# A change to a kernel

A Trainium2 kernel in raw Bass. Each change is traced through the code before it is run; then its result is given, and at the end why.

## The inputs

From the reference program:

~~~python
D_MODEL = 1024
BATCH = 1
SEQ = 256
DEPTH = 2
PLE_DIM = 256
EPS = 1e-6
CHUNK = 64
ROPE_THETA = 10000.0
RET_HEADS = 4
RET_DK = 128
RET_DV = 256
RET_QK = RET_HEADS * RET_DK
RET_V = RET_HEADS * RET_DV
GDN_HEADS = 8
GDN_DK = 128
GDN_DV = 128
GDN_QK = GDN_HEADS * GDN_DK
GDN_V = GDN_HEADS * GDN_DV
GDN_CONV_DIM = 2 * GDN_QK + GDN_V
CONV_WIDTH = 4
D_FF = 2816
N_EXPERTS = 8
TOP_K = 2
D_FF_EXPERT = 1408
N_DENSE = (DEPTH + 1) // 2
N_MOE = DEPTH // 2
OFF_RQ = RET_QK
OFF_RK = OFF_RQ + RET_QK
OFF_RV = OFF_RK + RET_V
OFF_RG = OFF_RV + RET_V
OFF_GQKV = OFF_RG + GDN_CONV_DIM
OFF_GZ = OFF_GQKV + GDN_V
OFF_GA = OFF_GZ + GDN_HEADS
OFF_GB = OFF_GA + GDN_HEADS
OFF_MG_RET = OFF_GB + D_MODEL
D_IN = OFF_MG_RET + D_MODEL
SPLIT_IDX = (OFF_RQ, OFF_RK, OFF_RV, OFF_RG, OFF_GQKV, OFF_GZ, OFF_GA, OFF_GB, OFF_MG_RET)
N_MIXERS = 2
N_A_LAYERS = (DEPTH + 1) // 2
N_B_LAYERS = DEPTH // 2
HG_EXPAND = 128
HG_HEADS = D_MODEL // HG_EXPAND
HG_KDIM = HG_EXPAND
HG_CHUNK = 32
def setup_inputs(seed=0):
    out = dict(first_inputs(seed))
    for name, value in second_inputs(seed + 1).items():
        if name != "x":
            out[name + "_2"] = value
    return out
def setup_inputs(seed=0):
    import zlib
    import numpy as np
    out = dict(_drawn_inputs(seed))
    spreads = {}
    factors = {'norm_ple': 8.0}
    for name, (base, spread) in spreads.items():
        noise = np.random.default_rng([zlib.crc32(name.encode()), seed]).standard_normal(out[name].shape)
        drawn = base * np.exp(spread * noise) if base else spread * noise
        out[name] = jnp.asarray(drawn.astype(out[name].dtype))
    for name, factor in factors.items():
        out[name] = (out[name] * factor).astype(out[name].dtype)
    return out
~~~

## The kernel

This version passes the check below. Parts that the changes do not touch are left out, as marked.

~~~python
from contextlib import ExitStack
import numpy as np
import concourse.bass as bass
from concourse import mybir
F32 = mybir.dt.float32
U32 = mybir.dt.uint32
I32 = mybir.dt.int32
ALU = mybir.AluOpType
ACT = mybir.ActivationFunctionType
AX = mybir.AxisListType.X
P = 128
T = 256
TT = T // P
# ... lines 14 to 19 left out
HALF = 4
# ... lines 21 to 23 left out
GROUPS = (4, 4, 3)
# ... lines 25 to 57 left out
    half = 64
# ... lines 59 to 77 left out
def host_layout(x):
# ... lines 79 to 84 left out
    for l in range(DEPTH):
# ... lines 86 to 91 left out
        b[f"alog{l}"] = np.broadcast_to(x["a_log"][l][None, :], (P, GH))
        b[f"dtb{l}"] = np.broadcast_to(x["dt_bias"][l][None, :], (P, GH))
# ... lines 94 to 101 left out
def build(nc, columns, ins, out, unit_freed):
    ctx = ExitStack()
    with ctx:
        def sb(name, shape, dt=F32):
            return ctx.enter_context(nc.sbuf_tensor(name, shape, dt))
        sems = []
        def sem(name):
            sems.append(ctx.enter_context(nc.semaphore(name)))
            return sems[-1]
        NCOL, NFIRST = ins["small"].shape[1], columns["first"][0]
# ... lines 112 to 120 left out
        def col(name, a=0, b=None):
            o, w = columns[name]
            return small[:, o + a:o + (w if b is None else b)]
        def area(k0, n, **shape):
            v = work[:, int(k0 * 1024):int(k0 * 1024) + n]
            return v
        ident, ones = col("ident"), col("mI", P, T)
        triu = col("mI", 0, P)
        triu_ones = col("mI", 0, T)
        eps, mhalf, mean = col("eps"), col("mhalf"), col("mean")
        used = [0]
        def small_tile(n):
            used[0] += n
            assert used[0] <= 660
            return tiny[:, used[0] - n:used[0]]
        ssum, msq, rstd, rstd2 = small_tile(2), small_tile(2), small_tile(2), small_tile(2)
        gsq = small_tile(2 * KT).rearrange("p (k j) -> p k j", j=2)
        hsum, hms, hrs = small_tile(16), small_tile(16), small_tile(16)
        bst, bag, brs = small_tile(12), small_tile(4), small_tile(2)
        gcol, beta = small_tile(16), small_tile(16)
        gx, gab, gab2 = small_tile(16), small_tile(16), small_tile(16)
        gcn, nea = small_tile(16), small_tile(8)
        gates, lg8, sel8 = (small_tile(16) for _ in range(3))
        nm1, e8, es = small_tile(2), small_tile(16), small_tile(2)
        mod = small_tile(48)
        gmix, gmix2, grow, grow2 = small_tile(8), small_tile(8), small_tile(8), small_tile(8)
        lbe, lbr, lbs, oml = small_tile(8), small_tile(8), small_tile(8), small_tile(8)
        small_in, rest_in, x_in, pos_in = sem("small_in"), sem("rest_in"), sem("x_in"), sem("pos_in")
        crow_in = sem("crow_in")
        slab_in = [sem(f"slab_in{i}") for i in range(R)]
        slab_used = sem("slab_used")
        psum_full = sem("psum_full")
        act_step, dve_step, pool_step = sem("act_step"), sem("dve_step"), sem("pool_step")
        h_new, u_raw, plg_raw, rb_out = sem("h_new"), sem("u_raw"), sem("plg_raw"), sem("rb_out")
        sq_done, sq_sum, ms_done, rstd_done = sem("sq_done"), sem("sq_sum"), sem("ms_done"), sem("rstd_done")
        diag_done, y_part = sem("diag_done"), sem("y_part")
        u_ready, u_mul, u_shift = sem("u_ready"), sem("u_mul"), sem("u_shift")
        nat_ready, t_by_dve, t_by_act = sem("nat_ready"), sem("t_by_dve"), sem("t_by_act")
        rope_in, rope_cos, rope_out = sem("rope_in"), sem("rope_cos"), sem("rope_out")
        rope_tab = sem("rope_tab")
        ret_v, ret_g, ret_s, ret_var, ret_rs = (sem(n) for n in ("ret_v", "ret_g", "ret_s", "ret_var", "ret_rs"))
        conv_in, conv_acc, conv_out, gz_out = sem("conv_in"), sem("conv_acc"), sem("conv_out"), sem("gz_out")
        ab_x, ab_abs, ab_soft, ab_bc, g_ready = sem("ab_x"), sem("ab_abs"), sem("ab_soft"), sem("ab_bc"), sem("g_ready")
        sq_out, nrm_root, qk_norm = sem("sq_out"), sem("nrm_root"), sem("qk_norm")
        v_beta, dec_arg, dec_exp, dec_mask, kb_out, a_out = (
            sem(n) for n in ("v_beta", "dec_arg", "dec_exp", "dec_mask", "kb_out", "a_out"))
# ... lines 167 to 172 stand in the diff
            sem(n) for n in ("rows_out", "pick_act", "pick_dve", "put_act", "put_dve", "rows_act", "rows_dve", "put_done"))
        pk_pick, pk_silu, pk_mul, pk_turn = sem("pk_pick"), sem("pk_silu"), sem("pk_mul"), sem("pk_turn")
        pk_half, slab_late = sem("pk_half"), [sem(f"slab_late{i}") for i in range(R)]
        cond_out, mod_out, y_out = sem("cond_out"), sem("mod_out"), sem("y_out")
        ada_in, ada_sum = [sem(f"ada_in{i}") for i in range(4)], sem("ada_sum")
        hg_q, hg_f, hg_lb, hg_ff, hg_ln, hg_b, hg_exp, hg_mul, hg_nat, hg_a, hg_s, hg_lo = (
            sem(n) for n in ("hg_q", "hg_f", "hg_lb", "hg_ff", "hg_ln", "hg_b", "hg_exp", "hg_mul", "hg_nat", "hg_a", "hg_s", "hg_lo"))
        at_v, at_s, at_p, at_t, at_o, at_lse, at_lo, at_part = (
            sem(n) for n in ("at_v", "at_s", "at_p", "at_t", "at_o", "at_lse", "at_lo", "at_part"))
        y_zero, gate_row, ple_out, plg_out, hg_v, hg_gt, tab_sin = (
            sem(n) for n in ("y_zero", "gate_row", "ple_out", "plg_out", "hg_v", "hg_gt", "tab_sin"))
        up_phase, snap_out, quad_out, w_sum, t_sum = (
            sem(n) for n in ("up_phase", "snap_out", "quad_out", "w_sum", "t_sum"))
        gsq_done, rms_ln, rms_done = sem("gsq_done"), sem("rms_ln"), sem("rms_done")
        down_phase, d_tok, d_sum, y_copy, y_mix, y_new = (
            sem(n) for n in ("down_phase", "d_tok", "d_sum", "y_copy", "y_mix", "y_new"))
        q_phase, q_snap, q_sum, q_out, tq_ready = (
            sem(n) for n in ("q_phase", "q_snap", "q_sum", "q_out", "tq_ready"))
        out_done = sem("out_done")
        block = ctx.enter_context(nc.Block())
        T_ORDER = []
        S_ORDER = []
        for l in range(DEPTH):
            T_ORDER += [f"oret{l}", f"ogdn{l}"]
            S_ORDER += [f"mix{l}", f"ffn{l}", f"ple{l}"]
        S_ORDER += ["final"]
        for l in range(DEPTH):
            T_ORDER += [f"so{l}"]
            S_ORDER += [f"smix{l}", f"spost{l}", f"sffn{l}", f"spostf{l}"]
        COLUMN_ORDER = ["ffn1", "final", "smix0"]
        RMS_ORDER = [n for n in S_ORDER if n not in COLUMN_ORDER]
        RAW_ORDER = ["mix0", "ple0", "mix1", "ffn1", "ple1"]
        U_ORDER = ["mix0", "ffn0", "ple0", "mix1", "ffn1", "ple1"]
        H_ORDER = ["mix0", "ffn0", "ple0", "mix1", "ffn1", "ple1", "final", "smix0", "sffn0", "smix1", "sffn1"]
        def turned(name):
            return T_ORDER.index(name) + 1
        slabs = []
        def slab_list():
            def wide(name, w, k0, n, c0, c):
                slabs.append((name, w[k0:k0 + n * P, c0:c0 + c].rearrange("(k p) c -> p k c", p=P), n, c))
            def linear(name, w, c0, width, kt=KT):
                for j in range(width // 512):
                    for half in range(kt // 4):
                        wide(name, w, half * 512, 4, c0 + j * 512, 512)
            def quad(name, w, c0):
                for j, half in ((1, 1), (0, 0), (1, 0), (0, 1)):
# ... lines 219 to 332 left out
        def tick(s_, by=1):
            ticks[id(s_)] = ticks.get(id(s_), 0) + by
            last[0] = (s_, ticks[id(s_)])
            if s_ is psum_full:
                full_at[current[0]] = last[0]
            return s_
# ... lines 339 to 350 left out
        def full(eng, name):
            eng.wait_ge(*full_at[name])
            return ps[slot_of[name]]
        def free(name):
            freed_now[name] = (name_of[id(last[0][0])], last[0][1])
# ... lines 356 to 359 left out
        def dstep(dve, i_):
            steps["dve"] += 1
            i_.then_inc(tick(dve_step), 1)
            dve.wait_ge(dve_step, steps["dve"])
# ... lines 364 to 377 left out
        def linear_t(pe, slab, unit, src=uT, first=None, early=False, between=None, ready=None):
            acc = take_unit(pe, unit)
            for half in range(2):
# ... lines 381 to 383 left out
                for m in range(4):
                    mm = linear_t_tile(pe, acc, w, half, m, src, first if m == 0 else None)
# ... lines 386 to 392 left out
        def linear_t_tile(pe, acc, w, half, m, src, first=None):
            for k in range(4):
                if first is not None:
                    u_wait(pe, first, half * 4 + k)
                mm = pe.matmul(acc[:, m * T:(m + 1) * T], w[:, k, m * P:(m + 1) * P],
                               src[:, half * 4 + k, :], start=(half == 0 and k == 0 and m % 2 == 0),
                               stop=(half == 1 and k == 3), skip_group_check=True)
            return mm
        def linear_n(pe, slab, unit, src=uT, halves=2):
            acc = take_unit(pe, unit)
            for half in range(halves):
                w = take_slab(pe, slab)
                for t in range(TT):
                    for k in range(4):
                        mm = pe.matmul(acc[:, t * 512:(t + 1) * 512], src[:, half * 4 + k, t * P:(t + 1) * P],
# ... lines 408 to 418 left out
        def token_blocks(src):
            return [[src[:, 4 * a:4 * a + 4, t * P:(t + 1) * P] for t in range(TT)] for a in range(2)]
# ... lines 421 to 423 left out
        def quad_phases_pe(pe, slab, natural, src=uT, sums=tq, sums_ready=None, first=None, s1=None, before_last=None,
# ... lines 425 to 436 left out
            (B11, B12), (B21, B22) = token_blocks(src)
# ... lines 438 to 536 left out
        def quad_add_dve(dve, slab, which, snaps, dst):
# ... lines 538 to 544 left out
            elif dst.shape[1] == KT:
# ... lines 546 to 571 left out
        def token_quad_dve(dve, name, src=uT, sums=tq):
            (B11, B12), (B21, B22) = token_blocks(src)
# ... lines 574 to 605 left out
        def sq_act(act, name, i, src):
            a, b = PARTS[i]
            act.activation(flat8(squares(name))[:, a * T:b * T], src, ACT.Square).then_inc(tick(sq_done), 1)
        def sq_block_act(act, name, i, src):
            act.activation(block_of(squares(name), i), block_of(src, i), ACT.Square).then_inc(tick(sq_done), 1)
# ... lines 611 to 677 left out
        def root_of_act(act, name):
# ... lines 679 to 681 left out
            act.activation(rbs, rbs, ACT.Exp, scale=-0.5).then_inc(tick(rms_done), 1)
# ... lines 683 to 697 left out
        def turn_pe(pe, name, src):
            pe.wait_ge(nat_ready, T_ORDER.index(name) + 1)
            for half in range(2):
                acc = take_unit(pe, f"t{half}{name}")
                for k in range(4):
                    for t in range(TT):
                        a = (half * 4 + k) * P
                        mm = pe.transpose(acc[:, k * T + t * P:k * T + (t + 1) * P], src[:, t, a:a + P], ident)
                mm.then_inc(tick(psum_full), 1)
        def turn_half_pe(pe, name, src, half):
            acc = take_unit(pe, f"t{half}{name}")
            for k in range(4):
                for t in range(TT):
                    a = (half * 4 + k) * P
                    mm = pe.transpose(acc[:, k * T + t * P:k * T + (t + 1) * P], src[:, t, a:a + P], ident)
            mm.then_inc(tick(psum_full), 1)
        def halves_pe(pe, name, src, lo_ready, lo_n, slab, unit, dst, early=False):
            pe.wait_ge(lo_ready, lo_n)
            turn_half_pe(pe, name, src, 0)
# ... lines 717 to 729 left out
            pe.wait_ge(nat_ready, turned(name))
            turn_half_pe(pe, name, src, 1)
# ... lines 732 to 736 left out
        def turn_lo_act(act, name, dst, gain):
            acc = full(act, f"t0{name}")
            for k in range(4):
                i_ = act.activation(dst[:, k, :], acc[:, k * T:(k + 1) * T], ACT.Identity, scale=gain[:, k:k + 1])
# ... lines 741 to 759 left out
        def turn_act(act, name, dst, gain, shift=None, same=False):
            unit = f"t1{name}"
            acc = full(act, unit)
            for k in range(4):
                g = gain[:, 0:1] if same else gain[:, 4 + k:5 + k]
                b = 0.0 if shift is None else shift[:, 4 + k:5 + k]
                i_ = act.activation(dst[:, 4 + k, :], acc[:, k * T:(k + 1) * T], ACT.Identity, bias=b, scale=g)
# ... lines 767 to 826 left out
        def rope_pool(pool, n, dst, cos, ready=None):
            pool.wait_ge(*((rope_in, n + 1) if ready is None else ready))
            pool.tensor_tensor(dst.rearrange("p (a t) -> p a t", a=4), rope_x[n % 2].rearrange("p (a t) -> p a t", a=4),
                               cos.unsqueeze(1).broadcast_to([P, 4, T]), ALU.mult).then_inc(tick(rope_cos), 1)
        def rope_dve(dve, n, dst, sin, half, scale=None, ready=None):
# ... lines 832 to 834 left out
            for a in (0, half):
                b = half - a
                i_ = dve.tensor_tensor(rope_tmp[a:a + half].rearrange("p (a t) -> p a t", a=4),
                                       rope_x[n % 2][b:b + half].rearrange("p (a t) -> p a t", a=4),
                                       sin[b:b + half].unsqueeze(1).broadcast_to([half, 4, T]), ALU.mult)
# ... lines 840 to 842 left out
            if scale is not None:
                dstep(dve, i_)
                d4 = dst.rearrange("p (a t) -> p a t", a=4)
                i_ = dve.tensor_tensor(d4, d4, scale.unsqueeze(1).broadcast_to([P, 4, T]), ALU.mult)
# ... lines 847 to 851 left out
        o_gdn = area(6, 2048).rearrange("p (t d) -> p t d", t=TT)
# ... lines 853 to 873 left out
        hsqr = area(19, 1024)
# ... lines 875 to 923 left out
        def mixer_tail_pe(pe, l):
# ... lines 925 to 966 left out
            halves_pe(pe, f"ogdn{l}", o_gdn, gdn_lo, l + 1, f"brgdn{l}", f"brgdn{l}", oT)
# ... lines 968 to 972 left out
        def beside_pe(pe, l, i):
# ... lines 974 to 976 left out
            src = oT if name == "brret" else uT
# ... lines 978 to 984 left out
            mm = linear_t_tile(pe, ps[slot_of[unit]], beside_slab[0], part, m, src)
# ... lines 986 to 988 left out
        def solve_pe(pe, l, half):
            def spread(n):
                i = l * GH + n
                pe.wait_ge(ab_bc, i + 1)
                acc = take_unit(pe, f"sp{l}{n}")
                b = bc[n % 2]
                pe.matmul(acc[:, 0:T], b[:, 0, :], triu_ones, start=True, stop=False)
                pe.matmul(acc[:, P:T], b[:, 1, :], triu, start=False, stop=True)
                pe.matmul(acc[:, 512:640], b[:, 2, :], ident, start=True, stop=True)
                pe.matmul(acc[:, 640:768], b[:, 3, :], ident, start=True, stop=True).then_inc(tick(psum_full), 1)
# ... lines 999 to 1009 left out
            h0 = half * HALF
            spread(h0)
            for n in range(h0, h0 + HALF):
                if n + 1 < h0 + HALF:
                    spread(n + 1)
                gram(n)
                for i in range(2):
                    beside_pe(pe, l, 24 * half + 2 * (n - h0) + i)
# ... lines 1018 to 1046 left out
            for i in range(HALF):
                mm = pe.matmul(acc[:, i * P:(i + 1) * P], XT[:, i, :], vb[:, 0, (h0 + i) * P:(h0 + i + 1) * P],
# ... lines 1049 to 1052 left out
            for i in range(HALF):
# ... lines 1054 to 1057 left out
            for i in range(HALF):
                mm = pe.matmul(acc[:, i * P:(i + 1) * P], XT[:, HALF + i, :], vb[:, 1, (h0 + i) * P:(h0 + i + 1) * P],
# ... lines 1060 to 1063 left out
            for i in range(HALF):
# ... lines 1065 to 1070 left out
        def mixer_act(act, l):
# ... lines 1072 to 1096 left out
            conv_tap_act(act, l, 2, gk)
            conv_tap_act(act, l, 3, gk)
            quad_snaps(act, gv, conv_snaps, ("P4", "P1"))
            root_act(act, l, 1)
            conv_silu(act, l, 2)
            square_act(act, l, 2)
            quad_snaps(act, gv, conv_snaps, ("P5", "P6"))
            root_act(act, l, 2)
            conv_silu(act, l, 3)
            square_act(act, l, 3)
            conv_tap_act(act, l, 4, gv)
            conv_tap_act(act, l, 5, gv)
            quad_snaps(act, gz, conv_snaps, ("P4",))
            act.activation(nea, col(f"alog{l}"), ACT.Exp).then_inc(tick(ab_abs), 1)
            quad_snaps(act, gz, conv_snaps, ("P1",))
            conv_silu(act, l, 4)
            act.wait_ge(ab_x, l + 1)
            astep(act, act.activation(gab, gx, ACT.Abs))
            astep(act, act.activation(gab2, gab, ACT.Exp, scale=-1.0))
            act.activation(gab, gab2, ACT.Ln, bias=1.0).then_inc(tick(ab_soft), 1)
            acc = full(act, f"ab{l}")
            act.activation(gbeta[:, :, 2:4], acc[:, 0:32].rearrange("p (t c) -> p c t", t=TT)[:, 8:16, :], ACT.Sigmoid).then_inc(tick(ab_soft), 1)
            quad_snaps(act, gz, conv_snaps, ("P5", "P6"))
            root_act(act, l, 3)
            conv_silu(act, l, 5)
            quad_done(act, gz)
            act.activation(o_gdn, o_gdn, ACT.Silu).then_inc(tick(gz_out), 1)
            turn_act(act, f"oret{l}", oT, col(f"ret_gn{l}"))
            for half in range(2):
                s = 2 * l + half
                for n in range(half * HALF, half * HALF + HALF):
                    i = l * GH + n
                    act.wait_ge(dec_arg, i + 1)
                    act.activation(dec[n % 2], dec[n % 2], ACT.Exp).then_inc(tick(dec_exp), 1)
                if half == 0:
                    merge_gate_act(act, l, "ret", 0)
                for lev in range(1, 7):
                    unit = f"m{lev}{l}{half}"
                    i_ = act.activation(MS.rearrange("p n c -> p (n c)"), full(act, unit)[:, :], ACT.Copy)
                    i_.then_inc(tick(m_out), 1)
                    free(unit)
                    if half == 1 and lev == 2:
                        merge_gate_act(act, l, "gdn", 0)
                merge_gate_act(act, l, ("ret", "gdn")[half], 1)
                for j, u in enumerate((U1, U2)):
                    unit = f"u{j + 1}{l}{half}"
# ... lines 1143 to 1149 stand in the diff
            acc = full(act, unit)
            if br == "ret" and j == 1:
                act.wait_ge(merged_out, 4 * l + 1)
            act.activation(sg[2 * (br == "gdn") + j], acc[:, :], ACT.Sigmoid).then_inc(tick(sig_out), 1)
            free(unit)
        def last_tap_act(act, l, j, src):
            w = col(f"conv{l}")
            for a in range(4):
                i_ = act.activation(cacc[j % 2][:, a, :], src[:, a, :], ACT.Copy,
                                    scale=w[:, (4 * j + a) * 4 + 3:(4 * j + a) * 4 + 4])
            return i_
        def conv_tap_act(act, l, j, slab):
            n = 6 * l + j
            if j >= 2:
                act.wait_ge(conv_acc, n - 1)
                act.wait_ge(conv_out, n - 1)
            act.wait_ge(q_out, 4 * quad_no[slab] + 2 * (j % 2) + 2)
            last_tap_act(act, l, j, cin[j % 2][:, :, 3:259]).then_inc(tick(conv_in, 2), 2)
        def conv_silu(act, l, j):
            act.wait_ge(conv_acc, 6 * l + j + 1)
            act.activation(cv[:, 4 * j:4 * j + 4, :], cacc[j % 2], ACT.Silu).then_inc(tick(conv_out), 1)
        def square_act(act, l, j):
            act.wait_ge(conv_out, 6 * l + j + 1)
            if j >= 2:
                act.wait_ge(*full_at[f"nrm{l}{j - 2}"])
            act.activation(sq[j % 2], cv[:, 4 * j:4 * j + 4, :].rearrange("p a t -> p (a t)"), ACT.Square).then_inc(tick(sq_out), 1)
        def root_act(act, l, j):
            unit = f"nrm{l}{j}"
            acc = full(act, unit)
            if 4 * l + j >= 1:
                act.wait_ge(qk_norm, 4 * l + j)
            i_ = act.activation(root, acc[:, :], ACT.Ln, bias=eps)
            astep(act, i_)
            free(unit)
            act.activation(root, root, ACT.Exp, scale=-0.5).then_inc(tick(nrm_root), 1)
        def mixer_dve(dve, l):
            if l == 0:
                raw_dve(dve, "mix0", 0, KT)
                for i in range(3):
                    sq_dve(dve, "mix0", i)
            spread_dve(dve, f"mix{l}")
            for half in range(2):
                dve.wait_ge(slab_used, raw_used[f"mix{l}"] - 1 + half)
                rescale_dve(dve, 4 * half, 4 * half + 4)
            if l == 0:
                dve.wait_ge(rest_in, 16)
# ... lines 1196 to 1204 left out
            dve.nop().then_inc(tick(ret_v), 1)
# ... lines 1206 to 1208 left out
            def retention(what):
# ... lines 1210 to 1237 left out
                if n == RET_H - 1:
                    dve.nop().then_inc(tick(nat_ready), 1)
# ... lines 1240 to 1264 left out
            def add(slab, *which):
                for w in which:
                    if slab in (gk, gv) and w[1] == "1":
                        dve.wait_ge(conv_acc, 6 * l + 2 * (slab == gv) + int(w[0]))
                    quad_add_dve(dve, slab, w, snap_buffers(24 if slab == gq else 0), o_gdn if slab == gz else conv_dst)
# ... lines 1270 to 1298 left out
            dve.tensor_tensor(g2(gx), ga, col(f"dtb{l}").unsqueeze(1).broadcast_to([P, TT, GH]), ALU.add).then_inc(tick(ab_x), 1)
# ... lines 1300 to 1308 left out
            i_ = dve.scalar_tensor_tensor(gbeta[:, :, 0:2].rearrange("p c t -> p t c"), g2(gx), -1.0,
                                     nea.unsqueeze(1).broadcast_to([P, TT, GH]), ALU.mult, ALU.mult)
# ... lines 1311 to 1317 left out
            for t in range(TT):
                unit = f"v{l}{t}"
                acc = full(dve, unit)
                i_ = dve.tensor_tensor(vb[:, t, :].rearrange("p (n c) -> p n c", c=P), acc[:, :].rearrange("p (n c) -> p n c", c=P),
                                       gbeta[:, :, 2 + t].unsqueeze(2).broadcast_to([P, GH, P]), ALU.mult)
# ... lines 1323 to 1331 left out
            turn_hi_dve(dve, f"ogdn{l}", oT, col(f"gdn_gn{l}").broadcast_to([P, KT]))
# ... lines 1333 to 1338 left out
            add_h(dve, [f"wo{l}{j}" for j in range(2)], f"ffn{l}")
        def merge_dve(dve, l, br, j):
            unit = f"br{br}{l}{j}"
            i = 4 * l + 2 * (br == "gdn") + j
            acc = full(dve, unit)
            dve.wait_ge(sig_out, i + 1)
            if i:
                dve.wait_ge(merged_out, i)
            m = merged[:, 4 * j:4 * j + 4, :].rearrange("p k t -> p (k t)")
            gate = sg[2 * (br == "gdn") + j]
            if br == "ret":
                dve.tensor_tensor(m, acc[:, :], gate, ALU.mult).then_inc(tick(merged_out), 1)
                free(unit)
            else:
                dstep(dve, dve.tensor_tensor(btmp, acc[:, :], gate, ALU.mult))
                free(unit)
                dve.tensor_tensor(m, m, btmp, ALU.add).then_inc(tick(merged_out), 1)
        def add_h(dve, units, following):
            for i, (a, b) in enumerate(PARTS):
                unit = units[a // 4]
                if i == 1:
                    dve.wait_ge(*bank_at[unit])
                    acc = ps[slot_of[unit]]
                else:
                    acc = full(dve, unit)
                hh = flat8(h)[:, a * T:b * T]
                dve.tensor_tensor(hh, hh, acc[:, (a % 4) * T:(a % 4 + b - a) * T], ALU.add).then_inc(tick(h_new), 1)
                if i in (0, 3):
                    free(unit)
                if i == 0 and following in RAW_ORDER:
                    raw_dve(dve, following, 0, 4)
                if i < 2:
                    sq_dve(dve, following, i)
            if following == "ffn1":
                raw_dve(dve, following, 4, KT)
            sq_dve(dve, following, 2)
            if following in RAW_ORDER and following != "ffn1":
                raw_dve(dve, following, 4, KT)
        def solve_dve(dve, l, half):
            s = 2 * l + half
            h0 = half * HALF
            def decay(n):
                unit = f"sp{l}{n}"
                acc = full(dve, unit)
                d = dec[n % 2]
                dve.tensor_scalar(d[:, 0:T], acc[:, 0:T], gcn[:, n:n + 1], 0.0, ALU.subtract, ALU.min)
# ... lines 1385 to 1394 stand in the diff
                dve.tensor_tensor(AT[:, n - h0, :], acc[:, 0:384], decS[n % 2], ALU.mult).then_inc(tick(a_out), 1)
                dve.tensor_tensor(QK[:, n - h0, :], acc[:, 512:896], decI[n % 2], ALU.mult).then_inc(tick(a_out), 1)
                free(unit)
            if half == 1:
                merge_dve(dve, l, "ret", 1)
            dve.wait_ge(c_out, 7 * s + 1)
            idb = ident.unsqueeze(1).broadcast_to([P, 8, P])
            dve.tensor_tensor(XT, idb, CT, ALU.subtract).then_inc(tick(x_out), 1)
            unit = f"x0{l}{half}"
            i_ = dve.tensor_copy(X.rearrange("p n c -> p (n c)"), full(dve, unit)[:, :])
            i_.then_inc(tick(x_out), 1)
            free(unit)
            xf, xtf = X.rearrange("p n c -> p (n c)"), XT.rearrange("p n c -> p (n c)")
            for lev in range(1, 7):
                if lev < 6:
                    unit = f"p{lev}{l}{half}"
                    acc = full(dve, unit)
                    i_ = dve.tensor_tensor(xf, xf, acc[:, :], ALU.subtract)
                    i_.then_inc(tick(x_out), 1)
                    free(unit)
                unit = f"q{lev}{l}{half}"
                acc = full(dve, unit)
                i_ = dve.tensor_tensor(xtf, xtf, acc[:, :], ALU.subtract)
                i_.then_inc(tick(x_out), 1)
                free(unit)
                if half == 0 and lev == 2:
                    merge_dve(dve, l, "ret", 0)
            unit = f"r{l}{half}"
            acc = full(dve, unit)
            v = vb[:, 1, half * 512:(half + 1) * 512]
# ... lines 1425 to 1447 stand in the diff
        def heads_pool(pool, n, k0, k1):
            pool.wait_ge(hn_ms, n + 1)
            pool.tensor_tensor(hrs[:, k0:k1], hms[:, k0:k1], mhalf[:, k0:k1], ALU.pow).then_inc(tick(hn_rs), 1)
        def mixer_pool(pool, l):
            if l == 0:
                pool.wait_ge(rest_in, 16)
            for j in range(2):
                rope_pool(pool, 2 * l + j, qk_ret[:, j * 1024:(j + 1) * 1024], col("cos1"))
            for n in range(RET_H):
                pool.wait_ge(ret_var, 4 * l + n + 1)
                pool.tensor_tensor(brs, brs, mhalf[:, 0:2], ALU.pow).then_inc(tick(ret_rs), 1)
            pool.wait_ge(g_ready, l + 1)
            def spread(n):
                if l * GH + n >= 2:
# ... lines 1462 to 1479 stand in the diff
                        pool.wait_ge(x_out, 13 * s + 1)
                    if lev >= 2:
                        pool.wait_ge(m_out, 6 * s + lev - 1)
                    m = col(f"mg{lev}").unsqueeze(1).broadcast_to([P, HALF, P])
                    pool.tensor_tensor(CT[:, 0:HALF, :], AT[:, :, 0:P], m, ALU.mult)
# ... lines 1485 to 1491 stand in the diff
        gbc = area(4, TT * 3 * P).rearrange("p (t r c) -> p t r c", t=TT, c=P)
        FFNS = [("ffn0", DENSE_E), ("ffn1", N_WIDE + len(SOLO)), ("sffn0", DENSE_E), ("sffn1", DENSE_E)]
        w_sums = [area(17 + 2 * k, 2048) for k in range(4)]
        def quad_area(name):
            if name == "ffn1":
                return area(12, 1024), area(13, 512), area(4, 512), area(13.5, 512), area(15.25, 512)
            return area(6, 1024), area(5.5, 512), area(7, 512), area(7.5, 512), area(8, 512)
        hid_all = area(0, DENSE_T * T).rearrange("p (a t) -> p a t", t=T)
        def hid_of(name, e, g):
            if name == "ffn1":
                return hid[g][:, 0:GROUPS[g], :]
            t0 = e * FE + sum(GROUPS[:g])
            return hid_all[:, t0:t0 + GROUPS[g], :]
        def token_sums(name):
            x = area(10, 2048) if name == "ffn1" else xn.rearrange("p t d -> p (t d)")
            return [x[:, 512 * i:512 * (i + 1)].rearrange("p (k t) -> p k t", t=P) for i in range(4)]
        QUAD0 = {"ffn0": 0, "ffn1": 6, "sffn0": 6 + 3 * N_WIDE, "sffn1": 12 + 3 * N_WIDE}
        WIDE = {name_: N_WIDE if name_ == "ffn1" else e_ for name_, e_ in FFNS}
        C_PHASES, SNAPS, QUADS = 7, 4, 3
        def quad_slabs(name, e, g):
            m0 = ffn_at[name][0] + (unit_slab(("up", e, g)) if name == "ffn1" else 4 * (3 * e + g))
            return {q: m0 + i for i, q in enumerate(("g0", "u0", "u1", "g1"))}
        def quad_order(name, e, g):
            first = ("P1", "P2", "P4") if name != "ffn1" and e + g == 0 else ("P1", "P4", "P2")
            return first + ("P6", "P5", "P7", "P3")
        def late_wait(pe, m):
            n0 = ffn_at["ffn1"][0]
            pe.wait_ge(slab_late[m % R], 16 * sum(n0 + j <= m and (n0 + j) % R == m % R for j in halved_slabs()))
        def slab_view(m, w):
            return ring[:, m % R, 0:4 * w].rearrange("p (k c) -> p k c", c=w)
        def quad_up_pe(pe, name, e, g):
            G, n, w = QUAD0[name] + 3 * e + g, GROUPS[g], GROUPS[g] * P
            at = quad_slabs(name, e, g)
            gate_bank, up_bank = ffn_at[name][1][0:2]
            a, b, c, d = gate_bank[:, 0:512], gate_bank[:, 512:1024], up_bank[:, 0:512], up_bank[:, 512:1024]
            lo = [uT[:, 0:4, t * P:(t + 1) * P] for t in range(TT)]
            hi = [uT[:, 4:8, t * P:(t + 1) * P] for t in range(TT)]
            T1, T2, T3, T4 = token_sums(name)
            S1, S2, S3, S4 = (s_[:, 0:4 * w].rearrange("p (k c) -> p k c", c=w) for s_ in w_sums)
            first = e + g == 0
            def product(acc, weights, x, start, u0=None, freed_slabs=0):
                for m in range(n):
                    for k in range(4):
                        if u0 is not None and m == 0:
                            u_wait(pe, name, u0 + k)
# ... lines 1537 to 1619 left out
        def quad_up_dve(dve, name, e, g, before_last=None, after_last=None):
# ... lines 1621 to 1644 left out
            if name == "ffn1":
                dstep(dve, dve.tensor_tensor(sil[:, 0:n * T], sil[:, 0:n * T], both_t[:, 0:n * T], ALU.mult))
                i_ = dve.tensor_tensor(hid[g][:, 0:n, :], sil[:, 0:n * T].rearrange("p (a t) -> p a t", t=T),
                                       gateb[:, e:e + 1, :].broadcast_to([P, n, T]), ALU.mult)
# ... lines 1649 to 1821 left out
        def ffn_dve(dve, name, gain, shift=None):
# ... lines 1823 to 1826 left out
            if name in ADA_IN:
                dve.wait_ge(cond_out, ADA_IN[name] + 1)
                dve.nop().then_inc(tick(ada_sum, ADA_B), ADA_B)
# ... lines 1830 to 2173 left out
        def moe_act(act):
# ... lines 2175 to 2182 left out
            for t in range(TT):
                act.activation(u_rows[:, t, :], full(act, f"rows{t}")[:, :], ACT.Identity,
                               scale=rstd[:, t:t + 1]).then_inc(tick(rows_out), 1)
# ... lines 2186 to 2223 left out
        def moe_dve(dve):
# ... lines 2225 to 2234 left out
            other, own = l2.unsqueeze(2).broadcast_to(full4), l2.unsqueeze(3).broadcast_to(full4)
            dve.tensor_tensor(four(gt4), other, own, ALU.is_gt)
            dstep(dve, dve.tensor_tensor(four(eq4), other, own, ALU.is_equal))
            low = col("low").rearrange("p (r e) -> p r e", e=EXPERTS).unsqueeze(1).broadcast_to(full4)
# ... lines 2239 to 2255 left out
            dstep(dve, dve.tensor_tensor(cmp8, key.unsqueeze(1).broadcast_to(full3), key.unsqueeze(2).broadcast_to(full3), ALU.is_gt))
            dstep(dve, dve.tensor_reduce(rank8, cmp8, AX, ALU.add))
            dstep(dve, dve.tensor_tensor(oh8, rank8.unsqueeze(1).broadcast_to(full3),
                                         col("order", 0, 8).unsqueeze(2).broadcast_to(full3), ALU.is_equal))
            dstep(dve, dve.tensor_tensor(ix8, oh8, col("order", 0, 8).unsqueeze(1).broadcast_to(full3), ALU.mult))
            dstep(dve, dve.tensor_reduce(ixs, ix8, AX, ALU.add))
            dve.tensor_copy(by_rank, ixs).then_inc(tick(rt_idx), 1)
            oh4 = oh8.unsqueeze(1).broadcast_to(full4)
            per_e = lambda x: x.rearrange("p (t e) -> p t e", t=TT).unsqueeze(2).broadcast_to(full4)
# ... lines 2265 to 2330 left out
        def moe_pool(pool):
            stat_pool(pool, "ffn1")
            pool.wait_ge(rt_l, 1)
            pool.tensor_copy(gbc, pg[:, :, 0:N_WIDE].unsqueeze(3).broadcast_to([P, TT, N_WIDE, P])).then_inc(tick(gate_b), 1)
# ... lines 2335 to 2393 left out
        def ple_dve(dve, l):
# ... lines 2395 to 2402 left out
            dve.tensor_tensor(plg[:, 0:4, :], acc[:, :].rearrange("p (k t) -> p k t", t=T),
                              rbs.unsqueeze(1).broadcast_to([P, 4, T]), ALU.mult).then_inc(tick(plg_raw), 1)
# ... lines 2405 to 2477 left out
        def postf_act(act, name, vec):
            n = 4 * int(name[-1])
            ready_root_act(act)
            def scaled(i):
                for k in range(*PARTS[i]):
                    i_ = act.activation(yg_ffn[:, k, :], y_of[:, k, :], ACT.Identity, scale=vec[:, k:k + 1])
# ... lines 2484 to 2492 left out
        def post_act(act, name, units, vec):
# ... lines 2494 to 2503 left out
            def scaled(i):
                acc = ps[slot_of[units[PARTS[i][0] // 4]]]
                for k in range(*PARTS[i]):
                    i_ = act.activation(yg_mix[:, k, :], acc[:, k % 4 * T:(k % 4 + 1) * T], ACT.Identity, scale=vec[:, k:k + 1])
# ... lines 2508 to 2519 left out
        def post_dve(dve, name, following):
# ... lines 2521 to 2526 left out
            for i, (a, b) in enumerate(PARTS):
                c = slice(a * T, b * T)
                dve.wait_ge(y_out, base + i + 1)
                i_ = dve.tensor_tensor(yg[:, a:b, :], yg[:, a:b, :], rbs.unsqueeze(1).broadcast_to([P, b - a, T]), ALU.mult)
# ... lines 2531 to 2548 left out
        S = [area(k, 1024).rearrange("p (n c) -> p n c", c=P) for k in (20, 2, 3, 4, 5, 14, 15, 21)]
# ... lines 2550 to 2613 left out
        def hgrn_act(act):
# ... lines 2615 to 2622 left out
            for j in range(2):
                act.activation(flat(hk, j), flat(hf, j), ACT.Sigmoid, scale=-1.0).then_inc(tick(hg_f), 1)
# ... lines 2625 to 2630 left out
            for j in range(2):
                act.wait_ge(hg_b, 2 * j + 1)
                act.activation(flat(hf, j), flat(hb, j), ACT.Exp).then_inc(tick(hg_exp), 1)
                act.activation(flat(ki, j), flat(hb, j), ACT.Exp, scale=-1.0).then_inc(tick(hg_exp), 1)
# ... lines 2635 to 2642 left out
            for t in range(TT):
                act_sq = full(act, f"ho{t}")
                for part in ((0, 1024),) if t == 0 else ((0, 512), (512, 1024)):
                    act.activation(hsq2[t][:, part[0]:part[1]], act_sq[:, part[0]:part[1]], ACT.Square).then_inc(tick(hn_sq), 1)
            turn_lo_act(act, "so0", oT, col("hgng"))
            post_act(act, "spost0", ["wo0", "wo1"], grow)
        def hgrn_dve(dve):
# ... lines 2650 to 2679 left out
            for j in range(2):
# ... lines 2681 to 2686 left out
                dve.tensor_tensor(ke[:, 4 * j:4 * j + 4, :].rearrange("p n (c s) -> p (n c) s", s=HG_C),
                                  bj[:, :, HG_C - 1:HG_C].broadcast_to([P, 4 * NC, HG_C]), bj, ALU.subtract).then_inc(tick(hg_b), 1)
# ... lines 2689 to 2691 left out
            dve.nop().then_inc(tick(hg_v), 1)
# ... lines 2693 to 2705 left out
            for t in range(TT):
                unit = f"ha{t}"
                acc = full(dve, unit)
                m = col("hg").bitcast(U32).unsqueeze(1).broadcast_to([P, GH, P])
                dve.copy_predicated(aT[:, t], m, acc[:, :].rearrange("p (n c) -> p n c", c=P)).then_inc(tick(hg_a), 1)
                free(unit)
            def state(c):
# ... lines 2713 to 2720 left out
                dstep(dve, dve.tensor_tensor(s_tmp, S[c], lasts[:, :, c:c + 1].broadcast_to([P, GH, P]), ALU.mult))
# ... lines 2722 to 2724 left out
            def head_sums(n, t, h0, h1):
                k = hcol[n]
                dve.wait_ge(hn_sq, n + 1)
                dstep(dve, dve.tensor_reduce(hsum[:, k:k + h1 - h0], hsq2[t][:, h0 * P:h1 * P].rearrange("p (n c) -> p n c", c=P), AX, ALU.add))
                dve.tensor_scalar(hms[:, k:k + h1 - h0], hsum[:, k:k + h1 - h0], 1.0 / P, EPS, ALU.mult, ALU.add).then_inc(tick(hn_ms), 1)
            def head_gate(n, t, h0, h1, ready):
# ... lines 2731 to 2733 left out
                heads = lambda x: x[:, h0 * P:h1 * P].rearrange("p (n c) -> p n c", c=P)
                i_ = dve.tensor_tensor(heads(hsq2[t]), heads(acc), hrs[:, k:k + h1 - h0].unsqueeze(2).broadcast_to([P, h1 - h0, P]), ALU.mult)
# ... lines 2736 to 2739 left out
                i_ = dve.tensor_tensor(hg[:, t, h0 * P:h1 * P], hg[:, t, h0 * P:h1 * P], hsq2[t][:, h0 * P:h1 * P], ALU.mult)
                dstep(dve, i_)
                if ready is not None:
                    dve.nop().then_inc(tick(ready), 1)
# ... lines 2744 to 2748 left out
            head_sums(5, 1, 0, HALF)
            head_sums(6, 1, HALF, GH)
            head_gate(5, 1, 0, HALF, hg_lo)
            head_gate(6, 1, HALF, GH, nat_ready)
# ... lines 2753 to 2874 left out
        def attn_dve(dve):
# ... lines 2876 to 2891 left out
            w4 = lambda x: x.rearrange("p (n t) -> p t n", t=TT).unsqueeze(3)
            pair_of = lambda x, j: x[:, :, j * 256:(j + 1) * 256].rearrange("p t (n c) -> p t n c", c=P)
            def pair_exponents(j):
# ... lines 2895 to 2899 left out
                dve.tensor_tensor(w_pair(wg, j), m.unsqueeze(1).broadcast_to([P, 3, 4]), w_pair(nmx, j),
                                  ALU.subtract).then_inc(tick(at_part), 1)
            def pair_weights(j):
# ... lines 2903 to 2915 left out
                dstep(dve, dve.tensor_tensor(w_pair(wg, j), w_pair(wg, j), s_.unsqueeze(1).broadcast_to([P, 3, 4]), ALU.mult))
                for g in range(2):
                    o = pair_of(ao[g], j)
                    i_ = dve.tensor_tensor(o, o, w4(wg[:, g * 16 + 4 * j:g * 16 + 4 * j + 4]).broadcast_to([P, TT, 2, P]), ALU.mult)
# ... lines 2920 to 2925 left out
            for what, g, j, p in AT_SEQ:
# ... lines 2927 to 2948 left out
                elif what == "s":
# ... lines 2950 to 2954 left out
                    m = col(f"at{g}").unsqueeze(1).broadcast_to([P, 2, 384])
# ... lines 2956 to 2966 left out
                elif what == "o":
# ... lines 2968 to 2973 left out
                    src = acc[:, :].rearrange("p (t n c) -> p t n c", t=TT, c=P)[:, :, 0:2, :]
                    dst = ao[g][:, :, j * 256:(j + 1) * 256].rearrange("p t (n c) -> p t n c", c=P)
                    i_ = dve.tensor_tensor(dst, src, w4((wg if g == 2 else rz)[:, c:c + 4]).broadcast_to([P, TT, 2, P]), ALU.mult)
                    i_.then_inc(tick(at_o), 1)
                    free(unit)
                    if g == 2:
                        dve.wait_ge(at_o, 2 * PAIRS + j + 1)
                        i_ = dve.tensor_tensor(pair_of(ao[0], j), pair_of(ao[0], j), pair_of(ao[2], j), ALU.add)
                        if j % 2:
                            i_.then_inc(tick(nat_ready if j == 3 else at_lo), 1)
# ... lines 2984 to 3007 left out
        def _(act):
# ... lines 3009 to 3019 left out
            act.nop().then_inc(tick(silu_out), 1)
# ... lines 3021 to 3025 left out
        def _(dve):
# ... lines 3027 to 3037 left out
            dve.nop().then_inc(tick(hid_out), 1)
# ... lines 3039 to 3065 left out
        def ffn_load(sp, e, slot, piece, gate, up, down, half=None):
            what, a, b = piece
            if what == "d":
                lo, hi = (0, b) if half is None else (half, half + 1)
                dst = ring[:, slot, lo * D:hi * D].rearrange("p (k c) -> p k c", c=D)
                src = down(e, (a + lo) * P, (hi - lo) * P).rearrange("a (k p) c -> p (a k) c", p=P)
            else:
# ... lines 3073 to 3075 left out
                src = (gate if what == "g" else up)(e, b * 512, sum(GROUPS[:a]) * P, w)[:, lo * P:hi * P, :]
                src = src.rearrange("a (k p) c -> p (a k) c", p=P)
            sp.dma_start(dst, src).then_inc((slab_late if half else slab_in)[slot], 16)
# ... lines 3079 to 3108 left out
        def _(sp):
            sp.dma_start(flat8(h), ins["x"]).then_inc(x_in, 16)
            n = 0
            for name, src, kt, c in slabs[:slab_n[0]]:
                if src is not None:
# ... lines 3114 to 3118 left out
                    sp.dma_start(dst, src).then_inc(slab_in[n % R], 16)
# ... lines 3120 to 3143 left out
def layout(inputs):
# ... lines 3145 to 3147 left out
    for k, v in blocks.items():
        columns[k] = (at, v.shape[1])
        at += v.shape[1]
# ... lines 3151 to 3154 left out
    arrays["crow"] = np.ascontiguousarray(np.broadcast_to(x["c_2"], (P, D)))
# ... lines 3156 to 3159 left out
    arrays["pos"] = np.ascontiguousarray(np.broadcast_to(x["positions_2"], (P, T)))
    return arrays, columns
def kernel(**inputs):
# ... lines 3163 to 3165 left out
    def write(nc, freed):
        ins = {k: nc.dram_tensor(f"in_{k}", a.shape, mybir.dt.from_np(a.dtype), kind="ExternalInput").ap()
# ... lines 3168 to 3176 left out
~~~

## The check

Each version is built for the chip and then run in the instruction-level simulator with its race detector on. The run must end, and the outputs must be finite and agree with the reference within bounds. A version can fail by a data race, a semaphore race, a deadlock, NaN or inf, wrong values, a read of memory that it has not written, or a refusal by the build. The simulator fills memory that was never written with NaN and refuses most reads of bytes that still belong to an earlier tile. The race detector takes semaphore waits and drains, with what follows from them, as order. Queue order serves between TensorE's matmuls and transposes, except in the row-tile case below; on another engine it does not order a compute instruction's write after an earlier compute instruction's read, whatever the distance. It also counts as data races, when nothing orders them, two engines on one PSUM bank and 32-partition quadrant, reads included; two matmuls from different row tiles of one tiling mode into one bank and quadrant; and two Pool instructions in which different Q7 cores both read or both write the same 16 partitions, the cores being counted from each operand's start partition. A wait on an engine's compute instruction covers its earlier compute instructions. Most reads of SBUF or PSUM bytes last written under another tensor's name are refused, padding included.

## Change 1, to the kernel above

~~~diff
--- before.py
+++ after.py
@@ -167,6 +167,7 @@
         c_out, x_out, m_out, u_out, r_out = (sem(n) for n in ("c_out", "x_out", "m_out", "u_out", "r_out"))
         hn_sq, hn_ms, hn_rs = sem("hn_sq"), sem("hn_ms"), sem("hn_rs")
         sig_out, merged_out, gdn_lo = sem("sig_out"), sem("merged_out"), sem("gdn_lo")
+        o_hi, o_lo, o_sq = sem("o_hi"), sem("o_lo"), sem("o_sq")
         silu_out, hid_out, gate_b = sem("silu_out"), sem("hid_out"), sem("gate_b")
         rt_l, rt_nm, rt_e, rt_m, rt_idx, rt_sel = (sem(n) for n in ("rt_l", "rt_nm", "rt_e", "rt_m", "rt_idx", "rt_sel"))
         rows_out, pick_act, pick_dve, put_act, put_dve, rows_act, rows_dve, put_done = (
@@ -1143,7 +1144,10 @@
                     i_ = act.activation(u, full(act, unit)[:, 0:512], ACT.Copy)
                     i_.then_inc(tick(u_out), 1)
                     free(unit)
-                act.activation(hsqr, full(act, f"o{l}{half}")[:, :], ACT.Square).then_inc(tick(hn_sq), 1)
+                acc = full(act, f"o{l}{half}")
+                act.activation(hsqr[:, 0:512], acc[:, 0:512], ACT.Square).then_inc(tick(o_sq), 1)
+                act.wait_ge(o_hi, s + 1)
+                act.activation(hsqr[:, 512:1024], acc[:, 512:1024], ACT.Square).then_inc(tick(hn_sq), 1)
             turn_lo_act(act, f"ogdn{l}", oT, col(f"gdn_gn{l}").broadcast_to([P, KT]))
         def merge_gate_act(act, l, br, j):
             unit = f"mg{br}{l}{j}"
@@ -1385,10 +1389,16 @@
                 dve.tensor_scalar(d[:, T:384], acc[:, P:T], gcn[:, GH + n:GH + n + 1], 0.0, ALU.subtract, ALU.min).then_inc(tick(dec_arg), 1)
                 dve.tensor_tensor(kb[n % 2], cv[:, 8 + n, :], acc[:, 512:768], ALU.mult).then_inc(tick(kb_out), 1)
                 free(unit)
+            o = [o_gdn[:, :, i * 512:(i + 1) * 512].rearrange("p t (n c) -> p t n c", c=P) for i in range(2)]
             decay(h0)
             for n in range(h0, h0 + HALF):
                 if n + 1 < h0 + HALF:
                     decay(n + 1)
+                if n == HALF:
+                    head_mean_dve(dve, s - 1, hsqr)
+                if n == HALF + 1:
+                    head_scale_dve(dve, s - 1, o[0])
+                    dve.nop().then_inc(tick(gdn_lo), 1)
                 unit = f"gr{l}{n}"
                 acc = full(dve, unit)
                 dve.wait_ge(dec_mask, 2 * (l * GH + n) + 2)
@@ -1425,23 +1435,30 @@
             i_ = dve.tensor_tensor(v, v, acc[:, 0:512], ALU.subtract)
             i_.then_inc(tick(r_out), 1)
             free(unit)
-            o = o_gdn[:, :, half * 512:(half + 1) * 512].rearrange("p t (n c) -> p t n c", c=P)
             if half == 0:
                 dve.wait_ge(gz_out, l + 1)
-            head_norm_dve(dve, s, f"o{l}{half}", o, hsqr)
-            dve.nop().then_inc(tick(nat_ready if half else gdn_lo), 1)
-        def head_norm_dve(dve, n, unit, gated, hsqr):
+            unit = f"o{l}{half}"
+            acc = full(dve, unit)
+            dve.tensor_tensor(o[half][:, 1], o[half][:, 1], acc[:, 512:1024].rearrange("p (n c) -> p n c", c=P), ALU.mult).then_inc(tick(o_hi), 1)
+            dve.wait_ge(o_sq, s + 1)
+            dstep(dve, dve.tensor_tensor(o[half][:, 0], o[half][:, 0], acc[:, 0:512].rearrange("p (n c) -> p n c", c=P), ALU.mult))
+            if half == 0:
+                dve.wait_ge(hn_sq, s + 1)
+                dve.nop().then_inc(tick(o_lo), 1)
+                free(unit)
+            else:
+                head_mean_dve(dve, s, hsqr)
+                free(unit)
+                head_scale_dve(dve, s, o[1])
+                dve.nop().then_inc(tick(nat_ready), 1)
+        def head_mean_dve(dve, n, hsqr):
             dve.wait_ge(hn_sq, n + 1)
             dstep(dve, dve.tensor_reduce(hsum[:, 0:8], hsqr.rearrange("p (n c) -> p n c", c=P), AX, ALU.add))
             dve.tensor_scalar(hms[:, 0:8], hsum[:, 0:8], 1.0 / P, EPS, ALU.mult, ALU.add).then_inc(tick(hn_ms), 1)
+        def head_scale_dve(dve, n, gated):
             dve.wait_ge(hn_rs, n + 1)
-            acc = full(dve, unit)
-            i_ = dve.tensor_tensor(hsqr.rearrange("p (n c) -> p n c", c=P), acc[:, :].rearrange("p (n c) -> p n c", c=P),
-                                   hrs[:, 0:8].unsqueeze(2).broadcast_to([P, 8, P]), ALU.mult)
-            dstep(dve, i_)
-            free(unit)
-            src = hsqr.rearrange("p (t n c) -> p t n c", n=4, c=P) if len(gated.shape) == 4 else hsqr.rearrange("p (n c) -> p n c", c=P)
-            dstep(dve, dve.tensor_tensor(gated, gated, src, ALU.mult))
+            scale = hrs[:, 0:8].rearrange("p (t n) -> p t n", t=TT).unsqueeze(3).broadcast_to([P, TT, 4, P])
+            dstep(dve, dve.tensor_tensor(gated, gated, scale, ALU.mult))
         def head_norm_pool(pool, n):
             pool.wait_ge(hn_ms, n + 1)
             pool.tensor_tensor(hrs[:, 0:8], hms[:, 0:8], mhalf[:, 0:8], ALU.pow).then_inc(tick(hn_rs), 1)
@@ -1462,18 +1479,21 @@
                     pool.wait_ge(kb_out, l * GH + n - 1)
                 pool.tensor_copy(bc[n % 2], gbeta[:, n, :].unsqueeze(2).broadcast_to([P, 4, P])).then_inc(tick(ab_bc), 1)
             spread(0)
+            spread(1)
             for half in range(2):
                 s = 2 * l + half
                 h0 = half * HALF
                 for n in range(h0, h0 + HALF):
                     i = l * GH + n
-                    if n + 1 < h0 + HALF:
+                    if h0 < n < h0 + HALF - 1:
                         spread(n + 1)
                     pool.wait_ge(dec_exp, i + 1)
                     if i >= 2:
                         pool.wait_ge(a_out, 2 * (i - 1))
                     pool.tensor_tensor(decI[n % 2], dec[n % 2], col("mI"), ALU.mult).then_inc(tick(dec_mask), 1)
                     pool.tensor_tensor(decS[n % 2], dec[n % 2], col("mS"), ALU.mult).then_inc(tick(dec_mask), 1)
+                    if n == HALF:
+                        head_norm_pool(pool, s - 1)
                 pool.wait_ge(a_out, 2 * (l * GH + h0 + HALF))
                 for lev in range(7):
                     if lev == 1:
@@ -1485,7 +1505,9 @@
                     pool.tensor_tensor(CT[:, HALF:8, :], AT[:, :, T:384], m, ALU.mult).then_inc(tick(c_out), 1)
                 if half == 0:
                     spread(HALF)
-                head_norm_pool(pool, s)
+                    spread(HALF + 1)
+                else:
+                    head_norm_pool(pool, s)
         sil = area(16, 1024)
         hid = [area(k, 1024).rearrange("p (a t) -> p a t", a=4) for k in range(3)]
         gateb = area(3, 3 * T).rearrange("p (e t) -> p e t", t=T)
~~~

### Trace

1. The diff, hunk by hunk.
- Semaphores: `o_hi`, `o_lo`, `o_sq` are new.
- `mixer_act`: the single Square of `o{l}{half}` into `hsqr` becomes two 512-column Squares. The first increments `o_sq`. The second waits for `o_hi` at s+1 and increments `hn_sq`.
- `solve_dve` top: `o` becomes a list of two views of `o_gdn`. `head_mean_dve(s-1)` is placed at n == 4, and `head_scale_dve(s-1)` with `gdn_lo` at n == 5.
- `solve_dve` end: `o_gdn` is multiplied in place by PSUM, high half then low. Half 0 frees the unit on `o_lo`. Half 1 runs mean, free, scale and `nat_ready`.
- `head_norm_dve` is split in two, and the scale now comes from `hrs`, viewed as (t n).
- `mixer_pool`: `spread(1)` and `spread(HALF + 1)` move earlier, the loop condition narrows, and half 0's `head_norm_pool` moves into trip n == 4 of half 1.

2. PSUM banks. The unit is 1024 fp32 columns per partition, two 2 KiB banks. Can ACT and DVE meet in one of them? DVE starts on `acc[:, 512:1024]` and ACT on `acc[:, 0:512]`. These are different banks, as a unit start on a bank pair gives. ACT enters the high bank only after `act.wait_ge(o_hi, s + 1)`, which is attached to the DVE multiply. DVE enters the low bank only after `dve.wait_ge(o_sq, s + 1)`, attached to ACT's first Square. While ACT squares the high bank DVE reads the low one. After `full`, the matmuls have completed. No two engines share a bank.

3. Counts at s = 0, 1, 2, 3. `o_hi`, `o_sq` and `hn_sq` each rise by one per s, so s+1 is exact. `s = 2 * l + half` stands in `mixer_act` already. Can DVE raise `o_hi` to s+2 before ACT has passed s+1? In half 0 DVE waits for `hn_sq` at s+1, and in half 1 `head_mean_dve(dve, s, hsqr)` waits for the same, so ACT is past. ACT's next `o_sq` needs the next `o` unit, which depends on later DVE work (`r_out`). `hn_sq` still totals 4 before the HGRN part, where `head_sums(5, ...)` and `head_sums(6, ...)` keep their numbers.

4. Frees. `free` records `last[0]`, the last tick. In half 0 that is the `o_lo` nop, reaching 1 for l=0 and 2 for l=1. Does a nop cover the reads? The Trainium skill's PSUM page warns that an increment on a sequencer nop is not a completion signal for work in flight. Here the low multiply is a `dstep`, whose wait covers the earlier high multiply, and the `hn_sq` wait covers both ACT Squares. All four reads are complete before the nop. In half 1 the last tick is `hn_ms`, on the `tensor_scalar` that follows the `hn_sq` wait and two dsteps. It covers the same reads.

5. Same-engine order on DVE. The Vector page says a same-engine read after write needs a wait. `head_scale_dve` reads all of `o[i]`. The low part was stepped, and the high part is earlier and covered by that wait. The reduction is stepped before `hms` is formed. The next `hsum` write comes much later, after further steps such as the scale's. The scale's dstep precedes the nops on `gdn_lo` and `nat_ready`, so PE may read `o_gdn` after them.

6. `gz_out`. `o_gdn` is written by ACT's Silu. `dve.wait_ge(gz_out, l + 1)` still precedes the first multiply in half 0, and half 1 is later on the same engine. The reader of half 0's columns is `halves_pe` on `gdn_lo` at l+1, in the mixer tail. `gdn_lo` rises once per layer, at n == 5 only, since half 0 covers n = 0..3.

7. Pool spreads. For l=0, `spread(0)` and `spread(1)` carry no kb wait. In half 0, `h0 < n < h0 + HALF - 1` gives n=1,2 and spreads 2,3. After the levels come spreads 4 and 5. Half 1 gives n=5,6 and spreads 6,7. All eight appear once and in order. Is bc[1] overwritten early by `spread(5)`? It waits for `kb_out` at 4, which is kb(3), and DVE reached that through `full(sp3)`, after PE read bc[1]. For l=1, spreads 8 and 9 wait for 7 and 8, both reached in layer 0. The order is kept.

8. Deadlock between Pool and DVE in half 1. DVE runs decay(4), decay(5), mean(s-1), then the gram stage of 4, waiting for `dec_mask` at 10. Decay(4) and decay(5) need spreads 4 and 5, issued before the half starts. Had `spread(5)` stayed behind other waits the order would matter, but it does not. Pool at n=4 waits for `dec_exp` 5 and `a_out` 6, writes decI and decS, then waits for `hn_ms` at s. DVE has raised that before its own gram stage 4. Next DVE needs decay(6), hence `spread(6)`, which Pool issues at n=5 with `kb_out` at 5, already reached. Then DVE waits for `hn_rs`, which Pool raised at n=4. There is no cycle. PE's slot for `sp4` or `sp5`, if it is `o{l}0`'s, is released by `o_lo` before decay(4).

9. Deadlock between ACT and DVE. ACT's second Square needs `o_hi`, issued by DVE straight after `full`. DVE's low multiply needs `o_sq`, which ACT issues with no wait but `full`. In half 1 the pattern repeats. ACT reaches half 1's Exp of dec only after `hn_sq`, and DVE's wait for `hn_sq` lies before decay(4). No loop forms.

10. `hrs`, `hms` and `hsqr` reuse. Pool writes `hrs` for s=1 after `hn_ms` at 2, which DVE raises after `head_scale_dve(0)`. DVE rewrites `hms` after waiting for `hn_rs`, so Pool's read is over. ACT rewrites `hsqr` after `full(o{l}1)`, which follows DVE's `r_out` and thus the half 0 reduction. `hsqr` at `area(19, 1024)` now stays live into the first two decays of half 1, during which dec, kb, bc, decI and decS are written. Their placement is in omitted lines, so an overlap can be neither shown nor excluded. Nothing printed puts one there.

11. Values. Formerly gated × (acc × hrs), now (gated × acc) × hrs, which differs only in rounding. `hsqr` groups are t*4+n, and `hrs` as (t n) with t=2 matches the view (t, n, c). The mean uses the squares of raw acc, not of the gated product. `o[half][:, 1]` is [P,4,128] against acc reshaped to [P,4,128].

12. Legality. Each new DVE multiply has one PSUM input and one SBUF input, within the one-PSUM-input rule, and writes fp32. Pool touches only SBUF. No other caller of `head_norm_dve` is printed, since the HGRN part uses `head_sums` and `head_gate`.

13. Weighing. The riskiest new access is the shared read of `o{l}{half}` by ACT and DVE, closed by `act.wait_ge(o_hi, s + 1)` and `dve.wait_ge(o_sq, s + 1)`. The delayed mean is closed by its place ahead of gram stage 4. The residual doubt is the unseen placement of buffers near area 19. The forecast is a pass.

Verdict before the run: it passes the check (chance of passing: 84 in 100).

### Result

The version passed the check. It also gave the right result on a Trainium2 chip.

## Why change 1 passed

A near version failed with a data race:

~~~text
PsumBankConflict: PSUM bank conflict (core 0): Activation READ(ps2) and the earlier DVE READ(ps2) both use PSUM bank 4, partitions 0-31, and nothing orders them: the earlier instruction is DVE instruction #245 and engine Activation is only synchronized with DVE instructions through #244.
Prior Instruction I-13072 : DVE TensorTensor wait:S[psum_full]>=49 out=[dt.float32@work_set+6144:[[26624, 128], [1024, 2], [1, 512]]] in=[dt.float32@work_set+6144:[[26624, 128], [1024, 2], [1, 512]], dt.float32@ps2_set:[[1024, 128], [1, 1024]]] op=AluOpType.mult  update:S[dve_step]++1
[cut]
~~~

From that version to this one:

~~~diff
--- before.py
+++ after.py
@@ -168,5 +168,5 @@
         hn_sq, hn_ms, hn_rs = sem("hn_sq"), sem("hn_ms"), sem("hn_rs")
         sig_out, merged_out, gdn_lo = sem("sig_out"), sem("merged_out"), sem("gdn_lo")
-        o_gated = sem("o_gated")
+        o_hi, o_lo, o_sq = sem("o_hi"), sem("o_lo"), sem("o_sq")
         silu_out, hid_out, gate_b = sem("silu_out"), sem("hid_out"), sem("gate_b")
         rt_l, rt_nm, rt_e, rt_m, rt_idx, rt_sel = (sem(n) for n in ("rt_l", "rt_nm", "rt_e", "rt_m", "rt_idx", "rt_sel"))
@@ -1145,5 +1145,8 @@
                     i_.then_inc(tick(u_out), 1)
                     free(unit)
-                act.activation(hsqr, full(act, f"o{l}{half}")[:, :], ACT.Square).then_inc(tick(hn_sq), 1)
+                acc = full(act, f"o{l}{half}")
+                act.activation(hsqr[:, 0:512], acc[:, 0:512], ACT.Square).then_inc(tick(o_sq), 1)
+                act.wait_ge(o_hi, s + 1)
+                act.activation(hsqr[:, 512:1024], acc[:, 512:1024], ACT.Square).then_inc(tick(hn_sq), 1)
             turn_lo_act(act, f"ogdn{l}", oT, col(f"gdn_gn{l}").broadcast_to([P, KT]))
         def merge_gate_act(act, l, br, j):
@@ -1437,12 +1440,14 @@
             unit = f"o{l}{half}"
             acc = full(dve, unit)
-            dstep(dve, dve.tensor_tensor(o[half], o[half], acc[:, :].rearrange("p (t n c) -> p t n c", n=4, c=P), ALU.mult))
-            if half == 1:
+            dve.tensor_tensor(o[half][:, 1], o[half][:, 1], acc[:, 512:1024].rearrange("p (n c) -> p n c", c=P), ALU.mult).then_inc(tick(o_hi), 1)
+            dve.wait_ge(o_sq, s + 1)
+            dstep(dve, dve.tensor_tensor(o[half][:, 0], o[half][:, 0], acc[:, 0:512].rearrange("p (n c) -> p n c", c=P), ALU.mult))
+            if half == 0:
+                dve.wait_ge(hn_sq, s + 1)
+                dve.nop().then_inc(tick(o_lo), 1)
+                free(unit)
+            else:
                 head_mean_dve(dve, s, hsqr)
-            else:
-                dve.wait_ge(hn_sq, s + 1)
-                dve.nop().then_inc(tick(o_gated), 1)
-            free(unit)
-            if half == 1:
+                free(unit)
                 head_scale_dve(dve, s, o[1])
                 dve.nop().then_inc(tick(nat_ready), 1)
~~~

The place most easily broken is the output unit `o{l}{half}` in PSUM, which ACT squares while DVE multiplies it into `o_gdn`. The PSUM page and the checker's stated rule both forbid two engines on one bank and quadrant at once, reads included.

Here the engines start on different halves: ACT on `acc[:, 0:512]`, DVE on `acc[:, 512:1024]`, two 2 KiB banks. They then swap. `act.wait_ge(o_hi, s + 1)` keeps ACT out of the high bank until DVE's multiply has completed, and `dve.wait_ge(o_sq, s + 1)` keeps DVE out of the low bank until ACT's first Square has completed. Each increment sits on the engine instruction itself, and neither first access waits for the other engine's read of the unit, so no cycle forms.

The near version had both engines read all 1024 columns after `full` alone. Its message names the DVE TensorTensor, which waits only on `psum_full`, reads `ps2_set` with `[1, 1024]`, and increments `dve_step`. That is the removed `dstep(... acc[:, :] ...)`. The Activation read of ps2 is likely the removed whole-unit Square, since its text is cut. Nothing ordered the two, in bank 4.

The trace in hindsight. The forecast was right. Step 2 decided it: different banks first, then `o_hi` and `o_sq` before the swap. Step 10's "Pool writes `hrs` for s=1 after `hn_ms` at 2, which DVE raises after `head_scale_dve(0)`" is true for that s, and the mean and scale order holds. Step 7 says bc[1] is safe because "`kb_out` at 4, which is kb(3)"; spread(5) waits for 5 - 1 = 4, which agrees. One sentence is too wide: step 12 says "Each new DVE multiply has one PSUM input and one SBUF input", but the multiply in `head_scale_dve` reads `gated` and `hrs`, both in SBUF; the one-PSUM-input rule holds all the same. Step 10 left the placement of buffers beside `area(19, 1024)` open on omitted lines; the pass settles that no overlap there broke this run. Step 8's remark that `sp4` or `sp5` may take the slot of `o{l}0` is conditional, since the slot table is omitted.

To carry over. When two engines start to read the same partitions of one PSUM unit after one matmul wait, with neither waiting for the other, check that they begin in different banks and that each crosses over only after a wait on the other's completed read; reads against reads count as a conflict.
